# A change to a kernel

A Trainium2 kernel in raw Bass. Each change is traced through the code before it is run; then its result is given, and at the end why.

## The inputs

From the reference program:

~~~python
D_MODEL = 1024
BATCH = 1
SEQ = 256
DEPTH = 2
CHUNK = 64
N_A = DEPTH // 2
N_B = DEPTH - N_A
N_DENSE = (DEPTH + 1) // 2
N_MOE = DEPTH // 2
GMLP_CHUNK = 128
A_FFN = 6 * D_MODEL
A_HALF = A_FFN // 2
A_GROUPS = 8
A_GROUP_DIM = A_HALF // A_GROUPS
B_HEAD_DIM = 64
B_HEADS = D_MODEL // B_HEAD_DIM
Q_BLOCK = 128
D_FF = ((8 * D_MODEL // 3 + 255) // 256) * 256
N_EXPERTS = 8
TOP_K = 2
D_EXPERT = 7 * D_MODEL // 2
RMS_EPS = 1e-6
NEG_INF = -1e30
HEAD_DIM = 64
ROT_DIM = HEAD_DIM // 4
ROPE_THETA = 500000.0
DIL_GROUPS = ((128, 1), (512, 4), (2048, 16))
HEADS_PER_DIL_GROUP = 2
N_HEADS_A = len(DIL_GROUPS) * HEADS_PER_DIL_GROUP
N_HEADS_B = 6
N_HEADS_M = 4
MOBA_BLOCK = 256
MOBA_TOPK = 3
MOBA_Q_CHUNK = 32
N_MEM = 256
D_FF_2 = 4 * D_MODEL
N_BRANCH = 3
WIDTH_A = N_HEADS_A * HEAD_DIM
WIDTH_A_OUT = HEADS_PER_DIL_GROUP * HEAD_DIM
WIDTH_B = N_HEADS_B * HEAD_DIM
WIDTH_M = N_HEADS_M * HEAD_DIM
D_IN = 3 * WIDTH_A + 3 * WIDTH_B + WIDTH_M + N_BRANCH * D_MODEL
def setup_inputs(seed=0):
    out = dict(first_inputs(seed))
    for name, value in second_inputs(seed + 1).items():
        if name != "x":
            out[name + "_2"] = value
    return out
def setup_inputs(seed=0):
    import zlib
    import numpy as np
    out = dict(_drawn_inputs(seed))
    spreads = {}
    factors = {'a_v_norm_g': 3.173,
     'kv_norm_g': 8.0,
     'kv_b_f': 3.658,
     'k_norm_g': 3.925,
     'b_norm_g': 4.478,
     'q_norm_g': 8.0,
     'norm_mix_2': 3.945,
     'norm_mem_2': 8.0}
    for name, (base, spread) in spreads.items():
        noise = np.random.default_rng([zlib.crc32(name.encode()), seed]).standard_normal(out[name].shape)
        drawn = base * np.exp(spread * noise) if base else spread * noise
        out[name] = jnp.asarray(drawn.astype(out[name].dtype))
    for name, factor in factors.items():
        out[name] = (out[name] * factor).astype(out[name].dtype)
    return out
~~~

## The kernel

This version passes the check below. Parts that the changes do not touch are left out, as marked.

~~~python
from contextlib import ExitStack
import concourse.bass as bass
from concourse import mybir
F32 = mybir.dt.float32
F32R = mybir.dt.float32r
BF16 = mybir.dt.bfloat16
I32 = mybir.dt.int32
U32 = mybir.dt.uint32
ALU = mybir.AluOpType
ACT = mybir.ActivationFunctionType
AX = mybir.AxisListType
P = 128
# ... lines 13 to 88 left out
T_FIRST = ([("nA", g) for g in range(4)] + [("wsT", i) for i in range(2)] + [("sp", j) for j in range(2 * A_GROUPS)]
           + [("au", c, b) for c in range(NA) for b in range(2)]
           + [("nF", g) for g in range(4)] + [("fu", c) for c in range(NF)]
           + [("nKV", g) for g in range(4)] + [("nB", g) for g in (2, 3, 0, 1)] + [("fT", 0)]
# ... lines 93 to 102 left out
    last = [None, None]
# ... lines 104 to 174 left out
def program(nc, x, mem, cst_d, masks_d, sml_d, gv_d, gm_d, gfin_d, a_w_spatial, kv_f, m_w_router, w_first, w_expert,
            w_layer, out):
    ctx = ExitStack()
    with ctx:
# ... lines 179 to 329 left out
        t_filled = sem("t_filled")
# ... lines 331 to 476 left out
        def _(sp):
# ... lines 478 to 491 left out
            sp.sem_inc(e_lo, E_RAW)
# ... lines 493 to 552 left out
        def _(act):
# ... lines 554 to 572 left out
            def split_rows(name, dest, gain, l=None, groups=4, start=0):
                for g in range(start, groups):
                    act.wait_ge(t_filled, filled((name, g), l))
# ... lines 576 to 621 left out
            def split_hidden(key, chunks, l=None):
                buf = key[1] % 2
                for b in range(chunks // 2):
                    k = (*key, b) if chunks == 4 else key
                    act.wait_ge(t_filled, filled(k, l))
# ... lines 627 to 672 left out
            def spatial():
                for j in range(1, NT * A_GROUPS, 2):
                    t, g = j // A_GROUPS, j % A_GROUPS
                    act.wait_ge(t_filled, filled(("sp", j)))
# ... lines 677 to 683 left out
            split_moved("nKV", x_hi, gains(G_KV), ("fd", NF - 2), ("fd", NF - 1), ("kv", 0, 0))
# ... lines 685 to 702 left out
            def odd_heads(name, dest, g, gain):
                act.wait_ge(t_filled, filled((name, g)))
# ... lines 705 to 750 left out
            act.sem_inc(e_used, RING)
# ... lines 752 to 828 left out
            for l in range(DEPTH):
# ... lines 830 to 856 left out
                for g in range(4):
                    act.wait_ge(t_filled, filled(("qT2", g), l))
# ... lines 859 to 868 left out
                act.wait_ge(t_filled, filled(("oT2", 2), l))
                act.activation(t_hi[:, 0:4, P:S], T[:, 0, :].rearrange("p (k n) -> p k n", k=4), ACT.Copy).then_inc(t_split, 1)
                act.wait_ge(t_filled, filled(("oT2", 3), l))
# ... lines 872 to 888 left out
        def _(dve):
# ... lines 890 to 953 left out
            def gated(key, other, l=None):
                if key != ("au", 0):
                    ahead((*key, 1), l)
                if key[1] > 0:
                    before = (key[0], key[1] - 1)
                    dve.wait_ge(t_filled, filled((*before, 1) if key[0] != "fu" else before, l))
# ... lines 960 to 1043 left out
            for c in range(NA):
                ahead(("av", c, 1))
                if c == 3:
                    for i in range(2):
                        dve.wait_ge(t_filled, filled(("wsT", i)))
# ... lines 1049 to 1075 left out
            for j in range(0, NT * A_GROUPS, 2):
                t, g = j // A_GROUPS, j % A_GROUPS
                dve.wait_ge(t_filled, filled(("sp", j)))
# ... lines 1079 to 1082 left out
            dve.sem_inc(t_done, NT * A_GROUPS)
# ... lines 1084 to 1089 left out
            add_and_split(("fd", NF - 2), ("fd", NF - 1), ("kv", 0, 0), "nKV", gains(G_KV))
# ... lines 1091 to 1120 left out
            dve.wait_ge(t_filled, filled(("fT", 0)))
# ... lines 1122 to 1139 left out
            def even_heads(name, dest, g, gain):
                dve.wait_ge(t_filled, filled((name, g)))
# ... lines 1142 to 1350 left out
            for l in range(DEPTH):
# ... lines 1352 to 1403 left out
                for g in range(4):
                    dve.wait_ge(t_filled, filled(("qT2", g), l))
# ... lines 1406 to 1408 left out
                for g in range(4):
                    dve.wait_ge(t_filled, filled(("kT2", g), l))
# ... lines 1411 to 1421 left out
                                      t_hi[:, k, P:S].bitcast(F32), ALU.subtract).then_inc(t_done, 1)
                def gate_branch(br, t, src):
                    for n in range(2):
                        gs = gat[:, t, br * D + n * BANK:br * D + (n + 1) * BANK]
                        last = dve.tensor_tensor(gs, gs, src(t, n), ALU.mult)
                    return last
                def branch_sums(br, t):
                    if (br, t) == (1, 1):
                        dve.wait_ge(unit_used, used(("pj", 2), l))
                    else:
                        dve.wait_ge(pj_sums, pj_no(br, t, l) - l)
                    gate_branch(br, t, lambda t, n: branch_banks(br)[n]).then_inc(branch, 1)
                def all_branches(t):
                    branch_sums(1, t)
                    dve.wait_ge(branch, pj_no(1, t, l))
                    dve.wait_ge(two_sums, l * NT + (t + 1))
                    dve.tensor_tensor(xr[:, t, :], xr[:, t, :], gat[:, t, D:2 * D], ALU.add).then_inc(xr_ready, 1)
                dve.wait_ge(proj_out, proj(("in", NQ + GATES[-1]), l))
                branch_sums(0, 0)
                ahead(("pj", 0), l)
                branch_sums(2, 0)
                all_branches(0)
                branch_sums(0, 1)
                branch_sums(2, 1)
                ahead(("pj", 1), l)
                split_rows("yT", x_hi, x_lo, None, l, groups=2)
                all_branches(1)
                s = unit_slot(at[0])
                dve.wait_ge(hi_ready, l * N_LAYER + (at[0] + 1))
                for n, signal in enumerate((wo_half, lo_ready)):
                    half = slice(n * UNIT // 2, (n + 1) * UNIT // 2)
                    dve.tensor_tensor(w_lo[:, s, half], raw[:, s, half], w_hi[:, s, half].bitcast(F32),
                                      ALU.subtract).then_inc(signal, 1)
                at[0] += 1
                split_rows("yT", x_hi, x_lo, None, l, start=2)
                add_and_split(("wo", 2), ("wo", 3), ("mu", 0, 0), "nU", layer_gain(l, 2), l)
                after_h("U", l)
                row_scale(h, "U", l)
                mlp("mu", "md", NU, 4, 2, lambda c, t: gu[:, t, :], l)
                ahead(("md", NU - 1, 1), l)
            dve.wait_ge(y_tile, DEPTH * 2 + sums_no("bo"))
            add_tile(0).then_inc(h_done, 1)
            dve.wait_ge(h_done, h_no("X", 0, DEPTH))
            order(dve.scalar_tensor_tensor(xr[:, 0, :], h[:, 0, :], 1.0, h[:, 0, :], ALU.mult, ALU.mult, accum_out=ss[:, 0:1]))
            dve.tensor_scalar(var[:, 0:1], ss[:, 0:1], 1.0 / D, EPS, ALU.mult, ALU.add).then_inc(n_var, 1)
            dve.wait_ge(n_sd, norm_no("X") + DEPTH * 3)
            order(refine(1, rs[:, 0:1]))
            dve.wait_ge(s_gfin, 16)
            dve.scalar_tensor_tensor(xr[:, 0, :], h[:, 0, :], rs[:, 0:1], gfin, ALU.mult, ALU.mult).then_inc(xr_ready, 1)
            for n in range(2):
                c = slice(n * BANK, (n + 1) * BANK)
                if n == 0:
                    dve.wait_ge(out_half, 1)
                else:
                    dve.wait_ge(unit_used, N_FIRST + DEPTH * N_LAYER)
                dve.tensor_tensor(h[:, 1, c], h[:, 1, c], Y[:, NT + n, :], ALU.add).then_inc(h_done, 1)
                dve.wait_ge(h_done, h_no("X", 1, DEPTH) + n)
                order(dve.scalar_tensor_tensor(pr[:, n, :], h[:, 1, c], 1.0, h[:, 1, c], ALU.mult, ALU.mult,
                                               accum_out=ss[:, n:n + 1]))
                if n == 0:
                    order(dve.tensor_scalar(ss[:, 0:1], ss[:, 0:1], 1.0 / D, EPS, ALU.mult, ALU.add))
            dve.scalar_tensor_tensor(var[:, 1:2], ss[:, 1:2], 1.0 / D, ss[:, 0:1], ALU.mult, ALU.add).then_inc(n_var, 1)
            dve.wait_ge(n_sd, norm_no("X") + DEPTH * 3 + 1)
            refine(1, rs[:, 1:2], 1).then_inc(rs_last, 1)
            dve.wait_ge(rs_last, 1)
            dve.scalar_tensor_tensor(xr[:, 1, BANK:D], h[:, 1, BANK:D], rs[:, 1:2], gfin[:, BANK:D],
                                     ALU.mult, ALU.mult).then_inc(xr_ready, 1)
        @block.tensor
        def _(pe):
            def products(acc, a_hi, a_lo, b_hi, b_lo, first, last):
                pe.matmul(acc, a_hi, b_hi, start=first, stop=False)
                pe.matmul(acc, a_lo, b_hi, start=False, stop=False)
                return pe.matmul(acc, a_hi, b_lo, start=False, stop=last)
            def up_unit(key, hf, banks, a_hi, a_lo, l=None):
                pe.wait_ge(lo_ready, used((*key, hf), l))
                for t in range(NT):
                    last = up_tile(key, hf, t, banks, a_hi, a_lo)
                last.then_inc(unit_used, 1)
            def up_moved(key, banks, name, rows, ready, l=None):
                for t, hf in ((0, 0), (0, 1), (1, 0), (1, 1)):
# ... lines 1502 to 1507 stand in the diff
                        rest = filled((name, 2 * t + hf), l)
                    else:
                        pe.wait_ge(t_done, filled((name, 2 * t + hf), l))
                        rest = None
                    last = up_tile(key, hf, t, banks, x_hi, x_lo, rest=rest)
                    if t == 1:
                        last.then_inc(unit_used, 1)
            def turn_first(name, rows, ready, l=None):
                ready(0)
                turn_rows(name, rows, l, groups=2)
            def h_tile(stage, l=None):
                return lambda t: pe.wait_ge(h_done, h_no(stage, t, l))
            def up_tile(key, hf, t, banks, a_hi, a_lo, in_halves=False, rest=None):
                s = unit_slot(UNITS[(*key, hf)])
                for q in range(4):
                    if in_halves and q == 2:
                        pe.wait_ge(lo_ready, 1)
                    if rest is not None and q == 2:
                        pe.wait_ge(t_done, rest)
                    kc = 4 * hf + q
                    w = slice(q * BANK, (q + 1) * BANK)
                    tok = slice(t * P, (t + 1) * P)
                    last = products(banks[t], a_hi[:, kc, tok], a_lo[:, kc, tok], w_hi[:, s, w], w_lo[:, s, w],
                                    kc == 0, kc == KC - 1)
                return last
            def up(key, banks, a_hi, a_lo, l=None):
                for hf in range(2):
                    up_unit(key, hf, banks, a_hi, a_lo, l)
            def beside_unit(key, hf, first, a_hi, a_lo, l=None):
                if hf == 0 and not first:
                    pe.wait_ge(proj_out, proj(key, l) - 1)
                up_unit(key, hf, side, a_hi, a_lo, l)
            def beside_half(key, hf, t, a_hi, a_lo, l=None, signal=None):
                if t == 0:
                    if hf == 0:
                        pe.wait_ge(proj_out, proj(key, l) - 1)
                    pe.wait_ge(lo_ready, used((*key, hf), l))
                last = up_tile(key, hf, t, side, a_hi, a_lo)
                if t == NT - 1:
                    last.then_inc(unit_used, 1)
                if signal is not None:
                    last.then_inc(signal, 1)
            def down_tile(key, t, a_hi, a_lo, first, final, between=None):
                s = unit_slot(UNITS[key])
                tok = slice(t * P, (t + 1) * P)
                for q in range(2):
                    if q == 1 and between is not None:
                        between()
                    for n in range(2):
                        w = slice(q * D + n * BANK, q * D + (n + 1) * BANK)
                        last = products(Y[:, 2 * t + n, :], a_hi[:, q, tok], a_lo[:, q, tok], w_hi[:, s, w], w_lo[:, s, w],
                                        first and q == 0, final and q == 1)
                return last
            def down(key, a_hi, a_lo, first, final, l=None):
                pe.wait_ge(lo_ready, used(key, l))
                for t in range(NT):
                    last = down_tile(key, t, a_hi, a_lo, first, final)
                last.then_inc(unit_used, 1)
            def down_by_columns(key, t, a_hi, a_lo):
                s = unit_slot(UNITS[key])
                tok = slice(t * P, (t + 1) * P)
                for n in range(2):
                    for q in range(2):
                        w = slice(q * D + n * BANK, q * D + (n + 1) * BANK)
                        last = products(Y[:, 2 * t + n, :], a_hi[:, q, tok], a_lo[:, q, tok], w_hi[:, s, w], w_lo[:, s, w],
                                        False, q == 1)
                    if n == 0:
                        last.then_inc(out_half, 1)
                return last
            def down_last_two(keys, parts, between, l=None, split=None):
                for t in range(NT):
                    for m, key in enumerate(keys):
                        if (t, m) == (1, 1) and key == ("md", NU - 1, 1) and l == DEPTH - 1:
                            down_by_columns(key, t, *parts[m]).then_inc(unit_used, 1)
                            continue
                        if (t, m) == (0, 1) and split is not None:
                            pe.wait_ge(t_done, filled(split, l))
                        if t == 0:
                            pe.wait_ge(lo_ready, used(key, l))
                        last = down_tile(key, t, *parts[m], False, m == 1)
                        if t == 1:
                            last.then_inc(unit_used, 1)
                        elif m == 1:
                            last.then_inc(y_tile, 1)
                        if (t, m) == (1, 0):
                            between()
            def out_moved(key, turned, rows, ready, between, l=None, beside_first=False):
                part = lambda i: (x_hi[:, 2 * i:2 * i + 2, :], x_lo[:, 2 * i:2 * i + 2, :])
                def turn_second():
                    ready(1)
                    turn_rows(turned, rows, l, start=2)
                for t, i in ((0, 0), (0, 1), (1, 0), (1, 1)):
                    middle = None
                    if (t, i) == (0, 1) and key == "wo":
                        turn_second()
                        pe.wait_ge(wo_half, l + 1)
                        middle = lambda: pe.wait_ge(lo_ready, used(("wo", 1), l))
                    elif (t, i) == (0, 1):
                        pe.wait_ge(bo_half, 1)
                        def middle():
                            turn_second()
                            pe.wait_ge(lo_ready, used(("bo", 1)))
                    elif t == 0:
                        pe.wait_ge(lo_ready, used((key, i), l))
                    if t == 1 or not beside_first:
                        pe.wait_ge(t_done, filled((turned, 2 * t), l))
                    last = down_tile((key, i), t, *part(i), i == 0, False, middle)
                    if t == 1:
                        last.then_inc(unit_used, 1)
                pe.wait_ge(t_done, filled((turned, 3), l))
                down_last_two([(key, 2), (key, 3)], [part(2), part(3)], between, l)
            def fill(key, l=None):
                prev = T_PREV[key]
                if prev is not None:
                    pe.wait_ge(t_done, filled(prev, l))
                return T[:, T_BANK[key], :]
            def turn_rows(name, rows, l=None, groups=4, start=0):
                for g in range(start, groups):
                    bank = fill((name, g), l)
                    t, k0, tok = token_tile(g)
                    for i in range(4):
                        c = (k0 + i) * P
                        last = pe.transpose(bank[:, i * P:(i + 1) * P], rows[:, t, c:c + P], ident)
                    last.then_inc(t_filled, 1)
            def turn_hidden(key, chunks, l=None):
                pe.wait_ge(hid_ready, hid(key, l))
                for b in range(chunks // 2):
                    k = (*key, b) if chunks == 4 else key
                    bank = fill(k, l)
                    for i in range(2):
                        for t in range(NT):
                            c = (2 * b + i) * P
                            last = pe.transpose(bank[:, i * S + t * P:i * S + (t + 1) * P], pr[:, t, c:c + P], ident)
                    last.then_inc(t_filled, 1)
            def project(key, n, a_hi, a_lo, l=None):
                if n >= 2:
                    pe.wait_ge(proj_out, proj(key, l) - 2)
                up(key, pair(n), a_hi, a_lo, l)
            def mlp(name, dname, n_chunks, chunks, per, between, l=None, moved=None):
                def downs(c, units):
                    last_fill = (name, c, chunks // 2 - 1) if chunks == 4 else (name, c)
                    pe.wait_ge(t_done, filled(last_fill, l))
                    for i in units:
                        sl = slice(4 * (c % 2) + 2 * i, 4 * (c % 2) + 2 * i + 2)
                        key = (dname, c, i) if per == 2 else (dname, c)
                        down(key, t_hi[:, sl, :], t_lo[:, sl, :], c == 0 and i == 0, False, l)
                for c in range(n_chunks):
                    banks = hid_banks((name, c))
                    if c == 0 and moved is not None:
                        up_moved((name, 0), banks, *moved, l)
                    else:
                        if c >= 2:
                            pe.wait_ge(hid_ready, hid((name, 0 if c == 2 else c - 1), l))
                        if (name, c) == ("au", 1):
                            pe.wait_ge(proj_out, proj(("av", NA - 1)))
                        up((name, c), banks, x_hi, x_lo, l)
                    if name == "au" and c == 0:
                        spatial()
                    if c in (1, 2):
                        turn_hidden((name, c - 1), chunks, l)
                    if c >= 2:
                        downs(c - 2, range(per))
                        turn_hidden((name, c), chunks, l)
                if per == 2:
                    downs(n_chunks - 2, range(per))
                c = n_chunks - 1
                last_two = [(c, 0), (c, 1)] if per == 2 else [(c - 1, 0), (c, 0)]
                if per == 2:
                    pe.wait_ge(t_done, filled((name, c, 1), l))
                else:
                    pe.wait_ge(t_done, filled((name, c - 1), l))
                k0 = [4 * (m % 2) + 2 * i for m, i in last_two]
                down_last_two([(dname, m, i) if per == 2 else (dname, m) for m, i in last_two],
                              [(t_hi[:, k:k + 2, :], t_lo[:, k:k + 2, :]) for k in k0], between, l,
                              split=(name, c) if per == 1 else None)
            def spatial():
                for j in range(NT * A_GROUPS):
                    t, g = j // A_GROUPS, j % A_GROUPS
                    pe.wait_ge(v_ready, t + 1)
                    if j < 2:
                        fill(("sp", j))
                    elif j >= 4:
                        pe.wait_ge((sp_v, sp_a)[j % 2], j // 2 - 1)
                    pe.matmul(spatial_bank(j), wsr[:, t, g, :], v_a[:, t, g * A_GD:(g + 1) * A_GD], start=True, stop=True)\
                        .then_inc(t_filled, 1)
            def turn_o0(chunks, l=None):
                pe.wait_ge(*((xr_ready, xr_no("O0")) if l is None else (o_done, o_no(0, l))))
                for c in range(chunks):
                    last = pe.transpose(Y[:, c // 4, c % 4 * P:(c % 4 + 1) * P], xr[:, 0, c * P:(c + 1) * P], ident)
                last.then_inc(o0_turned, 1)
            def softmax(items, value, beside, l=None):
                def logits(i):
                    if i >= 1:
                        pe.wait_ge(p_ready, item_no(i - 1, l))
                    c = 0
                    for o, tiles in items[i][1]:
                        for head, kp, kt, v, mask, forget in tiles:
                            dst = logit_bank[:, c:c + P]
                            q = qz[:, head, items[i][0] * P:(items[i][0] + 1) * P]
                            keys = slice(kt * P, (kt + 1) * P)
                            if forget is None:
                                last = pe.matmul(dst, q, kT[:, kp, keys], start=True, stop=mask is None)
                            else:
                                r = slice(0, HD + 1)
                                last = pe.matmul(dst, q[r, :], keys_of(forget)[r, keys], start=True, stop=mask is None)
                            if mask is not None:
                                last = pe.matmul(dst, identb[:, :], maskb[:, mask, :], start=False, stop=True)
# ... lines 1715 to 1721 left out
                    n = sum(len(tiles) for _, tiles in outs)
                    for j in range(n):
                        last = pe.transpose(U[:, j // 4, j % 4 * P:(j % 4 + 1) * P], p_sb[:, j * P:(j + 1) * P], ident)
                    last.then_inc(p_turned, 1)
                    if i + 1 < len(items):
                        logits(i + 1)
                    else:
                        turn_o0(KC if l is None else 6, l)
                    beside(i)
                    pe.wait_ge(pT_a, item_no(i, l))
                    pe.wait_ge(pT_v, item_no(i, l))
                    if i >= 1 and items[i - 1][0] != t:
                        pe.wait_ge(o_done, o_no(t - 1, l))
                    j = 0
                    for o, tiles in outs:
                        for m, tile in enumerate(tiles):
                            last = pe.matmul(o_bank[:, o * HD:(o + 1) * HD], pT_sb[:, j * P:(j + 1) * P], value(tile),
                                             start=m == 0, stop=m == len(tiles) - 1)
                            j += 1
                    last.then_inc(pv_done, 1)
            def keep_warm(n, bank=U[:, 0, :]):
                for i in range(n):
                    pe.matmul(bank, t_lo[:, 6, 0:P], t_lo[:, 4:6, :].rearrange("p k n -> p (k n)"), start=True, stop=True)
            pe.wait_ge(s_warm, 1)
            keep_warm(9)
            pe.wait_ge(s_const, 32)
            x_rows = lambda t: pe.wait_ge(s_x[t], 16)
            turn_first("nA", h, x_rows)
            keep_warm(12)
            x_rows(1)
            turn_rows("nA", h, start=2)
            keep_warm(2)
            for c in range(NA):
                if c == 0:
                    for hf in range(2):
                        for t in range(NT):
                            start = (hf, t) == (0, 0)
                            if start:
                                pe.wait_ge(half_lo, 1)
                            elif t == 0:
                                pe.wait_ge(lo_ready, used(("av", 0, hf)))
                            pe.wait_ge(t_done, filled(("nA", 2 * t + hf)))
                            last = up_tile(("av", 0), hf, t, pair(0), x_hi, x_lo, in_halves=start)
                        last.then_inc(unit_used, 1)
                else:
                    project(("av", c), c, x_hi, x_lo)
                if c == 2:
                    pe.wait_ge(s_wsp, 16)
                    for i in range(2):
                        bank = fill(("wsT", i))
                        for q in range(4):
                            last = pe.transpose(bank[:, q * P:(q + 1) * P], ws[:, 4 * i + q, :], ident)
                        last.then_inc(t_filled, 1)
            pe.wait_ge(proj_out, proj(("av", NA - 2)))
            mlp("au", "ad", NA, 4, 2, lambda: turn_first("nF", h, h_tile("A")))
            mlp("fu", "fd", NF, 2, 1, lambda: turn_first("nKV", h, h_tile("F")), moved=("nF", h, h_tile("A")))
            def forget_rows():
                pe.wait_ge(f_wf, 1)
                bank = fill(("fT", 0))
                for kc in range(KC):
                    w_f = [wf2[:, kc, n * HEADS:(n + 1) * HEADS] for n in range(2)]
                    for n, (w, part) in enumerate(((w_f[0], x_hi), (w_f[0], x_lo), (w_f[1], x_hi))):
                        last = pe.matmul(bank[0:HEADS, 0:S], w, part[:, kc, :],
                                         start=n == 0 and kc == 0, stop=n == 2 and kc == KC - 1)
                pe.wait_ge(f_diag, 1)
                pe.wait_ge(s_rest, 16)
                for t in range(NT):
                    last = pe.matmul(bank[0:HEADS, S + t * P:S + (t + 1) * P], ones[:, 0:HEADS], diag[:, t, :], start=True, stop=True)
                last.then_inc(t_filled, 1)
            def turn_heads(name, rows, groups):
                for g in groups:
                    before = odd_no(name, g) - 2
                    if before > 0:
                        pe.wait_ge(odd_done, before)
                    bank = fill((name, g))
                    for i in range(2):
                        for t in range(NT):
                            c = (2 * g + i) * P
                            last = pe.transpose(bank[:, i * S + t * P:i * S + (t + 1) * P], rows[:, t, c:c + P], ident)
                    last.then_inc(t_filled, 1)
# ... lines 1802 to 1808 stand in the diff
                        forget_rows()
                    if n >= 2:
                        pe.wait_ge(proj_out, proj(QKVG[n]) - 2)
                    for hf in range(2):
                        up_unit(QKVG[n], hf, pair(n), *((x_hi, x_lo) if QKVG[n][0] == "kv" else (t_hi, t_lo)))
                        if n == 3 and hf == 0:
                            pe.wait_ge(v_ready, NT + 1)
                            turn_heads("kT", k_t, range(2))
                if n == 0:
                    turn_rows("nB", h, groups=2)
            turn_heads("kT", k_t, range(2, 4))
            for hf in range(2):
                beside_unit(("kv", 2), hf, True, x_hi, x_lo)
            pe.wait_ge(proj_out, proj(("bi", 1)))
            up_unit(("kv", 3), 0, pair(0), x_hi, x_lo)
            pe.wait_ge(v_ready, NT + 2)
            turn_heads("qT", q_t, range(2))
            pe.wait_ge(lo_ready, used(("kv", 3, 1)))
            up_tile(("kv", 3), 1, 0, pair(0), x_hi, x_lo)
            turn_heads("qT", q_t, range(2, 4))
            up_tile(("kv", 3), 1, 1, pair(0), x_hi, x_lo).then_inc(unit_used, 1)
            pe.wait_ge(t_done, filled(("qT", 3)))
            pe.wait_ge(odd_done, odd_no("qT", 3))
            pe.wait_ge(s_ncum, 32)
            pe.wait_ge(s_zero, 1)
            pe.wait_ge(s_bf, 2)
            def beside1(i):
                for n in BESIDE1[i + 1]:
                    u, t = n // NT, n % NT
                    beside_half(("bi", 2 + u // 2), u % 2, t, t_hi, t_lo, signal=bi_tile0 if n == 6 else None)
            softmax(ITEMS1, lambda tile: v_t[:, tile[2], tile[3][1] * HD:(tile[3][1] + 1) * HD], beside1)
            pe.wait_ge(o0_done, o0_no())
            o_tile = lambda t: pe.wait_ge(xr_ready, xr_no("O"))
            out_moved("bo", "oT", xr, o_tile, lambda: turn_first("nM", h, h_tile("B")), beside_first=True)
            pe.wait_ge(r_wr, 1)
            for t in range(NT):
                if t == 1:
                    h_tile("B")(1)
                    turn_rows("nM", h, start=2)
                    keep_warm(7, Y[:, 2, :])
                pe.wait_ge(t_done, filled(("nM", 2 * t + 1)))
                for n, part in enumerate((x_hi, x_lo)):
                    for kc in range(KC):
                        last = pe.matmul(U[:, t, 0:2 * N_EXP], part[:, kc, t * P:(t + 1) * P], wr2[:, kc, :],
                                         start=n == 0 and kc == 0, stop=n == 1 and kc == KC - 1)
            last.then_inc(r_logits, 1)
            keep_warm(9, Y[:, 2, :])
            pe.wait_ge(r_chosen, 1)
            pe.matmul(U[:, 0, 16:16 + N_EXP], tri, chosen[:, 0, :], start=True, stop=True)
            pe.matmul(U[:, 1, 16:16 + N_EXP], ones, chosen[:, 0, :], start=True, stop=False)
            pe.matmul(U[:, 1, 16:16 + N_EXP], tri, chosen[:, 1, :], start=False, stop=True)
            pe.matmul(U[:, 0, 32:32 + N_EXP], ones, chosen[:, 0, :], start=True, stop=False)
            pe.matmul(U[:, 0, 32:32 + N_EXP], ones, chosen[:, 1, :], start=False, stop=True).then_inc(r_place, 1)
            keep_warm(6, Y[:, 2, :])
            pe.wait_ge(xr_rounded, NT)
            pe.wait_ge(xr_split, 1)
            def gather(m, f):
                for i in range(2):
                    bank = gather_bank(m, f)[:, i * 2 * SLOTS:(i + 1) * 2 * SLOTS]
                    c = slice((2 * f + i) * P, (2 * f + i + 1) * P)
                    for t in range(NT):
                        pe.matmul(bank, xr_hi[:, t, c], disp[m % 2][:, t, :], start=t == 0, stop=False)
                        if (m, f, i, t) == (0, 0, 0, 1):
                            keep_warm(2, U[:, 1, :])
                            pe.wait_ge(xr_split, NT)
                        last = pe.matmul(bank, xr_lo[:, t, c], disp[m % 2][:, t, :], start=False, stop=t == NT - 1)
                last.then_inc(e_gath, 1)
            def put_back(j, bank):
                t, n = j // 2, j % 2
                c = slice(n * BANK, (n + 1) * BANK)
                pe.matmul(bank, comb[:, t * P:(t + 1) * P], ye_hi[:, c], start=True, stop=False)
                pe.matmul(bank, comb[:, t * P:(t + 1) * P], ye_lo[:, c], start=False, stop=True).then_inc(e_scat, 1)
            npass = pe.alloc_register("npass")
            with pe.Fori(0, npass) as ps:
                disp0 = pe.snap(ps * (N_EXP // 2))
                n0 = pe.snap(ps * N_EXP)
                base = pe.snap(ps * N_EU)
                step0 = pe.snap(ps * N_STEP)
                gath0 = pe.snap(ps * (4 * N_EXP))
                scat0 = pe.snap(ps * (N_EXP * E_SCAT))
# ... lines 1889 to 1989 left out
            for l in range(DEPTH):
# ... lines 1991 to 2018 left out
                for name, cols in (("qT2", q_at), ("kT2", k_at)):
                    for g in range(4):
# ... lines 2021 to 2030 left out
                        last.then_inc(t_filled, 1)
# ... lines 2032 to 2040 left out
                for g, n in ((2, 4), (3, 2)):
# ... lines 2042 to 2045 left out
                    last.then_inc(t_filled, 1)
# ... lines 2047 to 2158 left out
~~~

## The check

Each version is built for the chip and then run in the instruction-level simulator with its race detector on. The run must end, and the outputs must be finite and agree with the reference within bounds. A version can fail by a data race, a semaphore race, a deadlock, NaN or inf, wrong values, a read of memory that it has not written, or a refusal by the build. The simulator fills memory that was never written with NaN and refuses most reads of bytes that still belong to an earlier tile.

## Change 1, to the kernel above

~~~diff
--- before.py
+++ after.py
@@ -1502,6 +1502,8 @@
                     if (t, hf) == (0, 1):
                         ready(1)
                         turn_rows(name, rows, l, start=2)
+                        if name == "nKV":
+                            pe.sem_inc(t_filled, 2)
                     pe.wait_ge(lo_ready, used((*key, hf), l))
                     if name == "nX":
                         pe.wait_ge(x_half, 4 * l + 2 * t + hf + 1)
@@ -1802,7 +1804,6 @@
             for n in range(4):
                 if n == 0:
                     up_moved(QKVG[0], pair(0), "nKV", h, h_tile("F"))
-                    pe.sem_inc(t_filled, 2)
                 else:
                     if n == 2:
                         pe.wait_ge(t_done, filled(("nB", 1)))
~~~

### Trace

1. The diff, in order.
   - Hunk 1, `up_moved`: adds `if name == "nKV": pe.sem_inc(t_filled, 2)` inside `(t, hf) == (0, 1)`, directly after `turn_rows(name, rows, l, start=2)`. It touches semaphore `t_filled` on the TensorE stream.
   - Hunk 2, projection loop, n == 0: removes the `pe.sem_inc(t_filled, 2)` that followed `up_moved(QKVG[0], pair(0), "nKV", ...)`. No buffer, bank or shape changes.

2. Is the total kept? `up_moved` is called with "nKV" only at n == 0; the printed `mlp` call passes "nF", and the "nX" branch has another name. The branch `(0, 1)` is taken once per call, so exactly one +2 remains. The count entering `turn_rows("nB", h, groups=2)` is unchanged, so there is no lost increment and no deadlock from the sum.

3. What is the +2 for? `T_FIRST` lists nKV 0..3, then nB in the order (2, 3, 0, 1), then fT. The printed stream fills only nB 0 and 1 by `turn_rows`, so the +2 stands for nB 2 and 3. With NA = 6 and NF = 11 (inferred from A_HALF = 3072 in 512-wide chunks and D_FF = 2816 in 256-wide ones), the fills before nKV are 4 + 2 + 16 + 12 + 4 + 11 = 49. If `filled` counts by that list (its body is left out), nKV 0..3 are 50, 51, 52, 53; nB 2, 3 are 54, 55; nB 0, 1 are 56, 57; fT is 58.

4. Old placement by hand. The trips of `up_moved` are (0,0), (0,1), (1,0), (1,1). The last does `pe.wait_ge(t_done, filled((name, 2 * t + hf), l))`, the wait for nKV 3. That wait needs the consumer to have split fill 53, so the transposes of groups 2 and 3 had completed and `t_filled` stood at 53. Then +2 made 55. The increment was ordered after every earlier increment by this wait.

5. New placement by hand. Trip (0,0) waits for nKV 0 and issues its tile. In trip (0,1), `ready(1)` waits on `h_done`, then `turn_rows` runs g = 2 and g = 3: `fill`, four `pe.transpose`, `last.then_inc(t_filled, 1)`. The sem_inc comes next, with no wait in between. The following `lo_ready` and `t_done` waits stand after it, and the latter is for nKV 1 only.

6. Does TensorE's program order hold the sem_inc until the transposes have finished? The Trainium skill, on its PSUM page, says that sequencer-only instructions such as semaphore operations wait only for earlier engine instructions to be dispatched, and that such an increment can fire while a matmul is still in flight; engine-attached updates fire on completion. The bare `pe.sem_inc` is of that class. So program order does not hold it.

7. Could the `fill` waits close it? `fill((name, 3))` waits on `t_done` for `T_PREV`, before the group 3 transposes issue. Whatever `T_PREV` holds, group 3's own increment comes after that wait. The entries of `T_PREV` are left out, but those for nKV 2 and 3 cannot be nKV 3 itself. The final increment of group 3 is therefore unordered with the sem_inc.

8. Which waits can be met wrongly? `split_rows` on ScalarE has `act.wait_ge(t_filled, filled((name, g), l))`, and nKV goes through `split_moved("nKV", ...)` there and `add_and_split(..., "nKV", ...)` on VectorE; their bodies are partly left out, but step 4's `t_done` wait needs nKV 3 split. With group 2 complete, the count is 52. The early +2 makes 54, which meets a wait for 53 while the last transpose is still writing its `T` bank. With neither group complete, 51 + 2 = 53 meets both 52 and 53. So the wait for 53 can be met either by the transpose's increment or by the sem_inc, and the reader would then take an unfinished PSUM bank.

9. The other neighbours: the nB 0 and 1 transposes still run after `up_moved`, past the nKV 3 wait, so waits for 56 and 57 cannot be met early. The removed line carried no wait with it.

10. Forecast: the totals agree and no hang is expected. The fault is an increment of `t_filled` not ordered with the completion increments of nKV 2 and 3, so a wait can be met by different increments. A bank read too early is its consequence; the semaphore race is met first by a detector following increments. The remaining doubt is whether the simulator treats the sem_inc as following the transposes in order.

Verdict before the run: it fails with a semaphore race (chance of passing: 17 in 100).

### Result

The version failed with a semaphore race.

~~~text
SemaphoreRace: Activation (I-2337) waits for semaphore $128 t_filled >= 52, which can be met by PE (I-11438) (incremented it to 52) and also by PE (I-11444) (incremented it to 55): on hardware the wait may pass after either.
~~~

## Trying a fix

Steps 5 to 8 found this: Activation's wait for nKV 2, `t_filled >= 52`, can pass on I-11438 (to 52) or on the moved `sem_inc` I-11444 (to 55). A repair must hold that +2 until fill 53 has completed.

~~~diff
--- before.py
+++ after.py
@@ -1504,4 +1504,5 @@
                         turn_rows(name, rows, l, start=2)
                         if name == "nKV":
+                            pe.wait_ge(t_filled, filled((name, 3), l))
                             pe.sem_inc(t_filled, 2)
                     pe.wait_ge(lo_ready, used((*key, hf), l))
~~~

The new wait counts both transpose completions, so the +2 follows every increment that the waits for 52 and 53 count; 53 to 55 stays the total. It needs only fills already issued, so it adds no cycle. The remaining risk is that the nB 2 and 3 readers in left-out lines now start before TensorE's wait for nKV 3 and relied on it. Completion of fill 53 likely covers them, so a pass is expected. Chance of passing: 84 in 100.

The patched version passed the check.

The run bears out that a wait for fill 53 before the +2 removes the race in the simulator; the patched version was not run on a chip. The patch cures the fault and keeps the increment inside `up_moved`. TensorE now issues its next tile only after its own group 3 transposes complete. That the nB readers were safe to start earlier was a guess at left-out lines, and the pass agrees.

## Why change 1 failed

The rule is on the Trainium skill's PSUM page: semaphore instructions run on the sequencer, which waits only for earlier engine instructions to be dispatched. Before the change, the last trip's `pe.wait_ge(t_done, filled((name, 2 * t + hf), l))`, for nKV 3, stood before the increment. By that page a chip would be harmed too: ScalarE could read a `T` bank that TensorE is still writing (not run).

The trace in hindsight. Steps 6 and 8 decided it, and both hold: program order does not hold a bare increment behind transposes in flight, and the case "51 + 2 = 53 meets both 52 and 53" covers the wait that the message names, though step 8 closes on the wait for 53.

Step 3 inferred NA, NF and the body of `filled`; the counts in the message bear them out. Step 7 left `T_PREV` open; the result shows that its wait does not protect the wait for group 2. The doubt in step 10 is settled: the simulator does not order the increment after the transposes. The patched version, which adds only a wait on their completion, passes.

To carry over. When a bare semaphore increment is moved earlier, check more than the total. For each wait that it could help to meet and that does not count it, the increment must still be ordered after the increments which that wait counts, or after the wait itself; program order behind engine instructions that raise the same semaphore does not give this.
